# A change to a kernel

A Trainium2 kernel in raw Bass. Each change is traced through the code before it is run; then its result is given, and at the end why.

## The inputs

From the reference program:

~~~python
D_MODEL = 1024
BATCH = 1
SEQ = 256
DEPTH = 2
D_FF = 2816
EPS = 1e-6
NSA_HEADS = 8
NSA_KV_GROUPS = 2
HEAD_DIM = 64
NSA_WIDTH = NSA_HEADS * HEAD_DIM
KV_WIDTH = NSA_KV_GROUPS * HEAD_DIM
CMP_BLOCK = 32
CMP_STRIDE = 16
CMP_HIDDEN = 128
SLC_BLOCK = 64
RATIO = SLC_BLOCK // CMP_STRIDE
SLC_TOP_N = 16
WINDOW = 512
Q_BLOCK = 128
FORCE_BONUS = 1e4
CONV_WIDTH = 512
CONV_K = 3
IN_SIZES = (NSA_WIDTH, 3 * NSA_HEADS, KV_WIDTH, KV_WIDTH, KV_WIDTH, KV_WIDTH,
            KV_WIDTH, KV_WIDTH, CONV_WIDTH, CONV_WIDTH, CONV_WIDTH)
IN_COLS = sum(IN_SIZES)
IN_SPLITS = tuple(int(s) for s in np.cumsum(IN_SIZES)[:-1])
MIX_OUT = NSA_WIDTH + CONV_WIDTH
RWKV_HEAD = 64
RWKV_HEADS = D_MODEL // RWKV_HEAD
DECAY_LORA = 64
AAA_LORA = 64
GATE_LORA = 128
LNX_EPS = 64e-5
CHUNK = 64
N_MIXERS = 2
FOX_HEADS = 16
FOX_HEAD_DIM = D_MODEL // FOX_HEADS
HGRN_EXPAND = 128
HGRN_HEADS = D_MODEL // HGRN_EXPAND
HGRN_HEAD_DIM = HGRN_EXPAND
N_FOX = (DEPTH + 1) // 2
def setup_inputs(seed=0):
    out = dict(first_inputs(seed))
    for name, value in second_inputs(seed + 1).items():
        if name != "x":
            out[name + "_2"] = value
    return out
def setup_inputs(seed=0):
    import zlib
    import numpy as np
    out = dict(_drawn_inputs(seed))
    spreads = {}
    factors = {'l0_cmp_pe_k': 8.0,
     'l1_w_dec1': 8.0,
     'l1_w_dec2': 8.0,
     'l1_ffn2_post_g': 2.978,
     'hgrn_gnorm_2': 51.713,
     'l1_lnx_b': 2.917}
    for name, (base, spread) in spreads.items():
        noise = np.random.default_rng([zlib.crc32(name.encode()), seed]).standard_normal(out[name].shape)
        drawn = base * np.exp(spread * noise) if base else spread * noise
        out[name] = __import__('jax').numpy.asarray(drawn.astype(out[name].dtype))
    for name, factor in factors.items():
        out[name] = (out[name] * factor).astype(out[name].dtype)
    return out
~~~

## The kernel

This version passes the check below. Parts that the changes do not touch are left out, as marked.

~~~python
from contextlib import ExitStack
import concourse.bass as bass
from concourse import mybir
F32 = mybir.dt.float32
F32R = mybir.dt.float32r
BF16 = mybir.dt.bfloat16
U32 = mybir.dt.uint32
ALU = mybir.AluOpType
ACT = mybir.ActivationFunctionType
AX_X = mybir.AxisListType.X
P = 128
SEQ = 256
D = 1024
KT = D // P
TT = SEQ // P
D_FF = 2816
SLAB = 2048
COLS = SLAB // KT
RING = 3
AHEAD = RING - 1
STEPS = D_FF // COLS
EPS = 1e-6
LNX_EPS = 64e-5
BIG = 1e32
STOP = 10
N_CONSTS = 5
MASKS_MADE = 43
SUBLAYERS = [("ffn", 3 * STEPS, 1), ("nsa", 17, 3), ("ffn", 3 * STEPS, 1), ("ffn", 3 * STEPS, 1), ("rwkv", 16, 3),
             ("ffn", 3 * STEPS, 1), ("fox", 16, 1), ("ffn", 3 * STEPS, 1), ("hgrn", 20, 1), ("ffn", 3 * STEPS, 1)]
def vector_names():
    names = []
    for ffn in ("l0_ffn1", "l0_ffn2", "l1_ffn1", "l1_ffn2"):
        names += [ffn + "_pre_g", ffn + "_post_g"]
# ... lines 34 to 51 left out
def build(nc, xT_dram, slabs_dram, vec_dram, small_dram, yT_dram, n_slabs):
    ctx = ExitStack()
    with ctx:
        def sb(name, shape, dt=F32):
            return ctx.enter_context(nc.sbuf_tensor(name, shape, dt))
        def sem(name):
            return ctx.enter_context(nc.semaphore(name))
        X = sb("residual", [P, KT, SEQ])
        RAW = sb("slab_raw", [P, RING, SLAB])
        HI = sb("slab_hi", [P, RING, SLAB], F32R)
        LO = sb("slab_lo", [P, RING, SLAB], F32R)
        XH = sb("operand_hi", [P, KT, SEQ], F32R)
        XL = sb("operand_lo", [P, KT, SEQ], F32R)
        MH = sb("mixed_hi", [P, KT, SEQ], F32R)
        ML = sb("mixed_lo", [P, KT, SEQ], F32R)
        SQ = sb("squares", [P, KT, SEQ])
        RSTD = sb("rstd_pre", [P, SEQ])
# ... lines 69 to 75 stand in the diff
        ZERO = sb("zeros", [P, 512], BF16)
        IDENT = sb("identity", [P, P])
        LMASK = sb("level_masks", [P, 7, 2, P], BF16)
        CARRY = sb("carry", [P, SEQ])
# ... lines 80 to 85 stand in the diff
        hi_ready = sem("hi_ready")
        lo_ready = sem("lo_ready")
        products_done = sem("products_done")
        consts_loaded = sem("consts_loaded")
# ... lines 90 to 95 stand in the diff
        xh_ready = sem("operand_hi_ready")
        xl_ready = sem("operand_lo_ready")
        ysq_ready = sem("squares_post_ready")
        yms_ready = sem("mean_post_ready")
        std_ready, ystd_ready = sem("std_pre_ready"), sem("std_post_ready")
        dve_order = sem("vector_order")
# ... lines 102 to 111 left out
        def slab(ring, n):
            return ring[:, n % RING, :].rearrange("p (k n) -> p k n", k=KT)
# ... lines 114 to 118 left out
            def after(self, instruction):
                self.n += 1
                instruction.then_inc(self.semaphore, 1)
                self.engine.wait_ge(self.semaphore, self.n)
        def split_hi(act, n, i=0):
            act.wait_ge(raw_loaded[n % RING], (i + n // RING) * 16 + 16)
            if n >= RING:
                act.wait_ge(products_done, i * RING + n - RING + 1)
            act.activation(HI[:, n % RING, :], RAW[:, n % RING, :], ACT.Copy).then_inc(hi_ready, 1)
        def split_lo(dve, n, i=0):
            dve.wait_ge(hi_ready, i * RING + n + 1)
            dve.tensor_tensor(LO[:, n % RING, :], RAW[:, n % RING, :], HI[:, n % RING, :].bitcast(F32),
                              ALU.subtract).then_inc(lo_ready, 1)
# ... lines 132 to 137 left out
        def product(pe, out, w, x, start, stop):
            pe.matmul(out, w[0], x[0], start=start, stop=False, skip_group_check=True)
# ... lines 140 to 150 stand in the diff
            act.wait_ge(ms_ready, s + 1)
            act.activation(STD[:, 0, :], MS_PRE, ACT.Sqrt, bias=EPSILON[:, 0:1]).then_inc(std_ready, 1)
# ... lines 153 to 178 stand in the diff
        def two(ap):
            return ap.rearrange("p (h t) -> p h t", h=2)
        def ffn_act(act, s, f, n0, op, col):
            for k in range(KT):
                act.wait_ge(x_ready, KT * s + k + 1)
# ... lines 184 to 189 stand in the diff
                act.activation(SILU, GS, ACT.Silu).then_inc(silu_ready, 1)
            def hidden_hi(j):
                act.wait_ge(hidden_ready, j + STEPS * f + 1)
                act.activation(HH, two(HID), ACT.Copy).then_inc(hh_ready, 1)
# ... lines 194 to 196 left out
            def step(n, j, i=0):
# ... lines 198 to 200 left out
                act.wait_ge(products_done, i * RING + n + 3)
                hidden_hi(j)
            with act.Fori(0, STEPS - 2) as i:
                step(n0 + 2, i + 1, i)
            step(n0 + 3 * STEPS - 4, STEPS - 1)
            turn_hi(act, n0 + 3 * STEPS - 1)
# ... lines 207 to 216 stand in the diff
                dve.wait_ge(products_done, i * RING + n + 1)
                dve.wait_ge(rstd_ready, s + 1)
                dve.tensor_tensor(two(GS), two(GATE), RSTD2, ALU.mult).then_inc(gate_taken, 1)
            def up_turn(n, j, i=0):
                turn_lo(dve, n, i)
                dve.wait_ge(products_done, i * RING + n + 1)
                dve.tensor_tensor(two(US), two(UP), RSTD2, ALU.mult).then_inc(up_taken, 1)
                dve.wait_ge(up_taken, j + STEPS * f + 1)
                dve.wait_ge(silu_ready, j + STEPS * f + 1)
                dve.tensor_tensor(HID, US, SILU, ALU.mult).then_inc(hidden_ready, 1)
            def hidden_lo(j):
                dve.wait_ge(hh_ready, j + STEPS * f + 1)
                dve.tensor_tensor(HL, two(HID), HH.bitcast(F32), ALU.subtract).then_inc(hl_ready, 1)
# ... lines 230 to 237 left out
            with dve.Fori(0, STEPS - 2) as i:
                step(n0 + 2, i + 1, i)
            step(n0 + 3 * STEPS - 4, STEPS - 1)
            turn_lo(dve, n0 + 3 * STEPS - 1)
            post_add(dve, order, s, post_col)
        def open_outputs(pe, s):
            for b in range(4):
# ... lines 245 to 257 stand in the diff
                for k in range(KT):
                    if op is not None and m == 0:
                        pe.wait_ge(xl_ready, KT * op + k + 1)
                    w = [slab(r, n)[:, k, m * P:(m + 1) * P] for r in (HI, LO)]
                    last = product(pe, bank[:, m * SEQ:(m + 1) * SEQ], w, (x[0][:, k, :], x[1][:, k, :]), k == 0, k == KT - 1)
# ... lines 263 to 270 stand in the diff
                column_products(pe, n0 + 2, GATE, i)
                pe.wait_ge(up_taken, i + STEPS * f + 1)
                column_products(pe, n0 + 3, UP, i)
# ... lines 274 to 281 stand in the diff
        QT = SCR[:, 2048:3072].rearrange("p (j t) -> p j t", j=4)
        KTB = SCR[:, 3072:4096].rearrange("p (b g t) -> p b g t", b=2, g=2)
        VB = SCR[:, 4096:4608].rearrange("p (b t c) -> p b t c", b=2, t=2)
        KV2 = SCR[:, 4608:5696].rearrange("p (v g t) -> p v g t", v=2, g=2)
        KV2H = MH[:].rearrange("p k t -> p (k t)")[:, 0:1088]
        KV2L = ML[:].rearrange("p k t -> p (k t)")[:, 0:1088]
        PEH = MH[:].rearrange("p k t -> p (k t)")[:, 1088:1152]
# ... lines 289 to 306 left out
        BANK = [PS[:, 4, :], PS[:, 5, :]]
        nsa_taken = sem("nsa_bank_taken")
        hn_ready = sem("normed_ready")
# ... lines 310 to 316 left out
        conv_in, conv_out, convh_ready, convl_ready = (sem("conv_" + x) for x in ("in", "out", "hi", "lo"))
        def mixer_operand_act(act, mixer, op):
# ... lines 319 to 333 stand in the diff
                    w = [slab(r, n)[:, k, cols[0]:cols[1]] for r in (HI, LO)]
                    xt = [y[:, k, t * P:(t + 1) * P] for y in x]
                    last = product(pe, out[t], xt, w, k == 0, k == KT - 1)
            return last
        def nsa_pool(pool):
            for qt in range(TT):
                for part, (a, b, base, step) in enumerate([(0, 16, qt * P - 31, -16), (16, 272, qt * P, -1)]):
# ... lines 341 to 354 left out
            pool.memset(Z[:, :, 0:2], 0.0).then_inc(consts_made, 1)
        def nsa_act(act, order, s, n0, op, col):
# ... lines 357 to 359 left out
            act.activation(PEH, VEC[:, PE_COL:PE_COL + 64], ACT.Copy).then_inc(xh_ready, KT)
            act.wait_ge(gates_ready, 1)
            act.activation(GATES, PS[:, 7, 0:48], ACT.Sigmoid).then_inc(gates_taken, 1)
            for i in range(2):
                turn_hi(act, n0 + i)
                act.wait_ge(products_done, n0 + i + 1)
                act.activation(QT[:, 2 * i:2 * i + 2, :], two(BANK[i % 2]), ACT.Copy, scale=HD ** -0.5).then_inc(nsa_taken, 1)
            turn_hi(act, n0 + 2)
            act.wait_ge(consts_made, N_CONSTS)
            act.wait_ge(products_done, n0 + 3)
# ... lines 370 to 376 left out
            act.activation(KV2H, SCR[:, 4608:5696], ACT.Copy).then_inc(xh_ready, KT)
            for b in range(2):
                turn_hi(act, n0 + 3 + b)
                act.wait_ge(products_done, n0 + 4 + b)
                bank = BANK[(3 + b) % 2]
# ... lines 382 to 384 left out
                act.activation(VB[:, b, :, :], bank[:, SEQ:2 * SEQ].rearrange("p (t c) -> p t c", t=2), ACT.Copy).then_inc(nsa_taken, 1)
            for v in range(2):
                turn_hi(act, n0 + 5 + v)
                act.wait_ge(products_done, n0 + 6 + v)
                bank = BANK[(5 + v) % 2]
                order.after(act.activation(HB[:, 2 * v:2 * v + 2], bank[:, 32:34], ACT.Copy))
                act.activation(GELU[:, v, :], bank[:, 0:32], ACT.Gelu_apprx_tanh, bias=HB[:, 2 * v:2 * v + 1]).then_inc(nsa_taken, 1)
# ... lines 392 to 394 left out
            for c in range(2):
                for i, dst in enumerate((CC, CU, CB)):
                    turn_hi(act, n0 + 7 + 3 * c + i)
                    act.wait_ge(products_done, n0 + 8 + 3 * c + i)
# ... lines 399 to 403 left out
                act.activation(MH[:, 4 + 2 * c:6 + 2 * c, :], two(CB), ACT.Copy).then_inc(convh_ready, 1)
# ... lines 405 to 422 left out
            def out_hi(j):
                act.wait_ge(o_ready, 4 * j + 4)
                act.activation(MH[:, j, :], PS[:, 6 + j % 2, 0:SEQ], ACT.Copy).then_inc(oh_ready, 1)
# ... lines 426 to 435 left out
            post_squares(act, s, n0 + 17)
# ... lines 437 to 444 stand in the diff
            dve.tensor_tensor(PEL, VEC[:, PE_COL:PE_COL + 64], PEH.bitcast(F32), ALU.subtract).then_inc(xl_ready, KT)
            dve.wait_ge(xh_ready, KT * (op + 3))
            dve.tensor_tensor(KV2L, SCR[:, 4608:5696], KV2H.bitcast(F32), ALU.subtract).then_inc(xl_ready, KT)
            for i in range(3, 7):
                turn_lo(dve, n0 + i)
            for c in range(2):
# ... lines 451 to 465 left out
                dve.tensor_tensor(ML[:, 4 + 2 * c:6 + 2 * c, :], two(CB), MH[:, 4 + 2 * c:6 + 2 * c, :].bitcast(F32),
                                  ALU.subtract).then_inc(convl_ready, 1)
            def bias(u):
# ... lines 469 to 474 left out
                bank = 2 * (u % 2)
                dve.scalar_tensor_tensor(SB[:, u % 2, 0:16 + nk], DIST[:, qt, 0:16 + nk], slope, PS[:, bank, 0:16 + nk],
                                         ALU.mult, ALU.add)
                dve.scalar_tensor_tensor(SB[:, u % 2, 16 + nk:16 + 2 * nk], DIST[:, qt, 16:16 + nk], slope,
                                         PS[:, bank + 1, 0:nk], ALU.mult, ALU.add).then_inc(biased, 1)
# ... lines 480 to 501 left out
            def out_lo(j):
                dve.wait_ge(oh_ready, j + 1)
                dve.tensor_tensor(ML[:, j, :], PS[:, 6 + j % 2, 0:SEQ], MH[:, j, :].bitcast(F32), ALU.subtract).then_inc(ol_ready, 1)
# ... lines 505 to 516 left out
            for i in range(4):
                turn_lo(dve, n0 + 13 + i)
# ... lines 519 to 524 stand in the diff
            for t in range(TT):
                for k in range(KT):
                    pe.wait_ge(hn_ready, k + 1)
# ... lines 528 to 535 stand in the diff
                n, bank = n0 + 3 + b, BANK[(3 + b) % 2]
                pe.wait_ge(nsa_taken, 2 + b)
                pe.wait_ge(lo_ready, n + 1)
                for k in range(KT):
                    product(pe, bank[:, 0:SEQ], [slab(r, n)[:, k, 0:P] for r in (HI, LO)], (XH[:, k, :], XL[:, k, :]),
                            k == 0, k == KT - 1)
                last = token_products(pe, n, [bank[:, SEQ + P * t:SEQ + P * (t + 1)] for t in range(TT)], (P, 2 * P))
                last.then_inc(products_done, 1)
            kh = KV2H.rearrange("p (v g t) -> p v g t", v=2, g=2)
            kl = KV2L.rearrange("p (v g t) -> p v g t", v=2, g=2)
            pe.wait_ge(xl_ready, KT * (op + 3))
            pe.wait_ge(gates_taken, 1)
            for v, name in enumerate(("w2_k", "w2_v")):
                n, bank = n0 + 5 + v, BANK[(5 + v) % 2]
                pe.wait_ge(nsa_taken, 4 + v)
                pe.wait_ge(lo_ready, n + 1)
# ... lines 552 to 558 left out
                last.then_inc(products_done, 1)
# ... lines 560 to 576 left out
            def scores(u):
# ... lines 578 to 581 left out
                bank = 2 * (u % 2)
# ... lines 583 to 585 left out
                pe.matmul(PS[:, bank + 1, 0:nk], q, KTB[a:a + HD, 1, g, 0:nk], start=True, stop=True).then_inc(scores_ready, 1)
# ... lines 587 to 620 left out
            open_outputs(pe, s)
            pe.wait_ge(convl_ready, 2)
# ... lines 623 to 630 stand in the diff
        XX = SCR[:, 2048:4096].rearrange("p (k t) -> p k t", k=KT)
        XI = [SCR[:, 4096 + 2048 * i:6144 + 2048 * i].rearrange("p (k t) -> p k t", k=KT) for i in range(2)]
        XI.append(SQ)
# ... lines 634 to 670 left out
        def rwkv_pool(pool):
            pool.memset(MASK2[:], 1.0).then_inc(pool_order, 1)
            pool.wait_ge(pool_order, 12)
            for w in range(2):
                v = MASK2[:, P * w:P * (w + 1)]
                pool.affine_select(out=v, in_=v, compare_op=ALU.is_ge, fill=0.0, base=w - 1, pattern=[[1, P]],
                                   channel_multiplier=-1).then_inc(consts_made, 1)
        def rwkv_act(act, order, s, n0, op, col):
            pre_squares(act, s)
            pre_std(act, s)
            def operand(i, hi):
                for k in range(KT):
                    act.wait_ge(rk_x, KT * i + k + 1)
                    act.activation(hi[:, k, :], XI[(0, 1, None, None, 2)[i]][:, k, :], ACT.Copy).then_inc(xh_ready, 1)
            def take(i):
                turn_hi(act, n0 + i)
                act.wait_ge(products_done, n0 + i + 1)
                bank = two(BANK[i % 2])
# ... lines 689 to 716 left out
            act.activation(RN, RN, ACT.Sqrt).then_inc(rk_n2root, 1)
            def factors(j, part):
                if part == 0:
# ... lines 720 to 722 left out
                    act.activation(S_T, PS[:, 6, SEQ:2 * SEQ], ACT.Sigmoid, bias=VEC[:, w0:w0 + 1]).then_inc(ew_act.semaphore, 1)
# ... lines 724 to 742 left out
            def outputs(j):
# ... lines 744 to 749 left out
                act.activation(RVR[:, 4:8], RVR[:, 0:4], ACT.Sqrt, scale=1.0 / HD, bias=EPSILON[:, 1:2]).then_inc(po_act.semaphore, 1)
                act.wait_ge(po_dve.semaphore, po_dve.at(j, "output"))
                act.activation(MH[:, j, :], FO, ACT.Copy).then_inc(po_act.semaphore, 1)
# ... lines 753 to 761 left out
        def rwkv_dve(dve, order, s, n0, op, col, post_col):
            pre_rstd(dve, s)
            mixer_norm_dve(dve, s, 1, col)
            dve.wait_ge(hn_ready, KT * 2)
            order.after(dve.tensor_tensor(XX[:, :, 1:SEQ], HN[:, :, 0:SEQ - 1], HN[:, :, 1:SEQ], ALU.subtract))
            order.after(dve.tensor_scalar(XX[:, :, 0:1], HN[:, :, 0:1], -1.0, None, ALU.mult))
            def mix(i, mu, out):
                for k in range(KT):
                    c = COL["mu%d" % mu] + k
                    dve.scalar_tensor_tensor(out[:, k, :], XX[:, k, :], VEC[:, c:c + 1], HN[:, k, :], ALU.mult,
                                             ALU.add).then_inc(rk_x, 1)
            def lo(i, x, hi, out):
                for k in range(KT):
                    dve.wait_ge(xh_ready, KT * (op + i) + k + 1)
                    dve.tensor_tensor(out[:, k, :], x[:, k, :], hi[:, k, :].bitcast(F32), ALU.subtract).then_inc(xl_ready, 1)
# ... lines 777 to 781 left out
            dve.wait_ge(xl_ready, KT * (op + 1))
            mix(2, 1, XI[0])
            turn_lo(dve, n0 + 1)
            dve.wait_ge(xl_ready, KT * (op + 2))
# ... lines 786 to 806 left out
            def factors(j, part):
                if part == 0:
# ... lines 809 to 814 left out
                    dve.tensor_tensor(EX, D_T, S_T, ALU.subtract).then_inc(ew_dve.semaphore, 1)
# ... lines 816 to 853 left out
            def outputs(j):
# ... lines 855 to 880 left out
                dve.tensor_tensor(ML[:, j, :], FO, MH[:, j, :].bitcast(F32), ALU.subtract).then_inc(po_dve.semaphore, 1)
# ... lines 882 to 889 left out
        def rwkv_pe(pe, s, n0, op):
# ... lines 891 to 899 left out
            for i in range(12):
# ... lines 901 to 907 left out
                else:
                    pe.wait_ge(xl_ready, KT * (op + 3))
                    pe.wait_ge(lo_ready, n0 + i + 1)
                    out = [BANK[i % 2][:, SEQ * t:SEQ * (t + 1)] for t in range(TT)]
                    token_products(pe, n0 + i, out, (0, COLS)).then_inc(products_done, 1)
# ... lines 913 to 923 left out
            pe.wait_ge(x_ready, KT * (s + 1))
# ... lines 925 to 938 left out
            def inverse(j):
# ... lines 940 to 958 left out
                for l in range(1, TOPS):
                    for c in range(2):
                        if l == 1:
                            pe.wait_ge(in_dve.semaphore, in_dve.at(j, "first"))
# ... lines 963 to 976 left out
            def outputs(j):
# ... lines 978 to 1010 left out
                pe.wait_ge(po_dve.semaphore, po_dve.at(j, "normed"))
# ... lines 1012 to 1020 left out
            pe.wait_ge(po_dve.semaphore, po_dve.at(NJ - 1, "output"))
# ... lines 1022 to 1029 stand in the diff
        FV = SCR[:, 6144:8192].rearrange("p (t c) -> p t c", t=2)
        FS = SCR[:, 8192:8704].rearrange("p (b s) -> p b s", b=2)
# ... lines 1032 to 1040 left out
        def fox_pool(pool):
            pool.memset(CAUSAL[:], 0.0).then_inc(pool_order, 1)
            pool.wait_ge(pool_order, 11)
            pool.affine_select(out=CAUSAL[:, P:2 * P], in_=CAUSAL[:, P:2 * P], compare_op=ALU.is_ge, fill=-1e30, base=0,
                               pattern=[[-1, P]], channel_multiplier=1).then_inc(consts_made, 1)
        def fox_act(act, order, s, n0, op, col):
# ... lines 1047 to 1052 left out
            for i in range(12):
                turn_hi(act, n0 + i)
                act.wait_ge(products_done, n0 + i + 1)
                bank = two(BANK[i % 2])
# ... lines 1057 to 1076 left out
            def out_hi(j):
                act.wait_ge(fo_ready, 4 * j + 4)
                act.activation(MH[:, j, :], PS[:, 6 + j % 2, 0:SEQ], ACT.Copy).then_inc(foh_ready, 1)
# ... lines 1080 to 1088 left out
                turn_hi(act, n0 + 12 + i)
            post_squares(act, s, n0 + 16)
# ... lines 1091 to 1098 stand in the diff
            dve.scalar_tensor_tensor(F_L, F_Z, -1.0, F_Z, ALU.mult, ALU.max).then_inc(forget_abs, 1)
            dve.wait_ge(forget_ln, 1)
            order.after(dve.scalar_tensor_tensor(F_Z, F_Z, 0.0, F_L, ALU.min, ALU.subtract))
            order.after(dve.tensor_tensor_scan(F_NEGC, F_ONES, F_Z, 0.0, ALU.mult, ALU.add))
# ... lines 1103 to 1120 left out
            def out_lo(j):
                dve.wait_ge(foh_ready, j + 1)
                dve.tensor_tensor(ML[:, j, :], PS[:, 6 + j % 2, 0:SEQ], MH[:, j, :].bitcast(F32), ALU.subtract).then_inc(fol_ready, 1)
# ... lines 1124 to 1134 left out
        def fox_pe(pe, s, n0, op):
            pre_mean(pe, s)
            f_cols = SMALLW[:, SMALL["f"][0]:SMALL["f"][0] + KT * 16].rearrange("p (k n) -> p k n", k=KT)
            for k in range(KT):
# ... lines 1139 to 1149 stand in the diff
                    token_products(pe, n0 + i, out, (0, COLS)).then_inc(products_done, 1)
            pe.wait_ge(fox_taken, 12)
            pe.wait_ge(forget_done, 1)
            pe.wait_ge(x_ready, KT * (s + 1))
# ... lines 1154 to 1188 left out
            pe.wait_ge(fpt_taken, 32)
# ... lines 1190 to 1197 stand in the diff
        GQ, GK, GB, GV = (SCR[:, 4096 + 2048 * i:6144 + 2048 * i] for i in range(4))
        FREE = SMALL["dec1"][0]
        GA = SMALLW[:, FREE:FREE + 2048]
        GX = SMALLW[:, FREE + 2048:FREE + 3072]
        GR = SMALLW[:, FREE + 4224:FREE + 4240]
        LB = SMALLW[:, FREE + 4240:FREE + 4304].rearrange("p (a k) -> p a k", a=8)
# ... lines 1204 to 1209 left out
        grs_ready, grb_ready, grb_taken, gn_ready, gnh_ready, gnl_ready = (
            sem("hgrn_" + x) for x in ("rstd", "rstd_wide", "rstd_taken", "normed", "normed_hi", "normed_lo"))
        def hgrn_act(act, order, s, n0, op, col):
# ... lines 1213 to 1217 left out
            def take(i):
                turn_hi(act, n0 + i)
                act.wait_ge(products_done, n0 + i + 1)
                bank, c = BANK[i % 2], 512 * (i % 4)
# ... lines 1222 to 1246 left out
            for b in range(4):
                act.wait_ge(go_ready, b + 1)
                act.activation(WB[0][:, 512 * b:512 * (b + 1)], PS[:, 4 + b, :], ACT.Square).then_inc(gsq_ready, 1)
            act.wait_ge(gms_ready, 1)
            act.activation(GR, PS[:, 0, 0:16], ACT.Sqrt, bias=EPSILON[:, 0:1], scale=float(D // P)).then_inc(gstd_ready, 1)
# ... lines 1252 to 1254 left out
            for b in range(4):
                act.wait_ge(gn_ready, b + 1)
                act.activation(MH[:, 2 * b:2 * b + 2, :], two(WB[0][:, 512 * b:512 * (b + 1)]), ACT.Copy).then_inc(gnh_ready, 1)
            for i in range(4):
                turn_hi(act, n0 + 16 + i)
            post_squares(act, s, n0 + 20)
# ... lines 1261 to 1268 stand in the diff
            order.after(dve.tensor_tensor(LB[:, 3, :], LB[:, 3, :], VEC[:, c + 2 * KT:c + 3 * KT], ALU.max))
            for i in range(3):
                last = dve.tensor_tensor(LB[:, i, :], VEC[:, c + i * KT:c + (i + 1) * KT], LB[:, 3, :], ALU.subtract)
            last.then_inc(lb_sub, 1)
            dve.wait_ge(lb_exp, 1)
            order.after(dve.tensor_tensor(LB[:, 4, :], LB[:, 0, :], LB[:, 1, :], ALU.add))
# ... lines 1275 to 1293 left out
            def exponents(l):
# ... lines 1295 to 1302 left out
                dve.tensor_tensor(w[:, :, 0, :], edge, b[:, :, 0, :], ALU.subtract).then_inc(we_ready, 1)
# ... lines 1304 to 1336 left out
            for b in range(4):
# ... lines 1338 to 1343 left out
                dve.tensor_tensor(ML[:, 2 * b:2 * b + 2, :], two(WB[0][:, a]), MH[:, 2 * b:2 * b + 2, :].bitcast(F32),
                                  ALU.subtract).then_inc(gnl_ready, 1)
# ... lines 1346 to 1348 left out
        def hgrn_pe(pe, s, n0, op):
            pre_mean(pe, s)
            def project(i):
# ... lines 1352 to 1358 stand in the diff
                    token_products(pe, n0 + i, out, (0, COLS)).then_inc(products_done, 1)
            def level(l):
# ... lines 1361 to 1368 left out
                else:
                    for u in range(2 * GH):
                        h, t = u // 2, slice(P * (u % 2), P * (u % 2 + 1))
# ... lines 1372 to 1378 stand in the diff
            pe.wait_ge(x_ready, KT * (s + 1))
# ... lines 1380 to 1406 left out
            pe.wait_ge(grb_taken, 4)
# ... lines 1408 to 1415 stand in the diff
            n, op = n + slabs, op + operands
# ... lines 1417 to 1422 stand in the diff
            for n in range(RING):
                sp.dma_start(RAW[:, n, :], slabs_dram[n, :, :]).then_inc(raw_loaded[n], 16)
            with sp.Fori(0, n_slabs // RING - 1) as i:
                for u in range(RING):
                    sp.wait_ge(lo_ready, i * RING + u + 1)
                    sp.dma_start(RAW[:, u, :], slabs_dram[bass.ds(i * RING + RING + u, 1), :, :]
                                 .rearrange("n p c -> p (n c)")).then_inc(raw_loaded[u], 16)
            for n in range(n_slabs - n_slabs % RING, n_slabs):
                sp.wait_ge(lo_ready, n - RING + 1)
                sp.dma_start(RAW[:, n % RING, :], slabs_dram[n, :, :]).then_inc(raw_loaded[n % RING], 16)
            sp.wait_ge(x_ready, KT * (len(plan) + 1))
            sp.dma_start(yT_dram.rearrange("(k p) t -> p k t", p=P), X[:]).then_inc(stored, 16)
            sp.wait_ge(stored, 16)
        @block.gpsimd
        def _(pool):
# ... lines 1438 to 1441 left out
            pool.affine_select(out=IDENT[:], in_=IDENT[:], compare_op=ALU.not_equal, fill=1.0, base=0,
                               pattern=[[-1, P]], channel_multiplier=1).then_inc(consts_made, 1)
# ... lines 1444 to 1462 left out
        @block.scalar
# ... lines 1464 to 1472 stand in the diff
                    f = f_of[s]
                    ffn_act(act, s, f, n, op, ffn_cols[f][0])
                if kind == "nsa":
                    nsa_act(act, order, s, n, op, COL["l0_mix_pre_g"])
                if kind == "rwkv":
                    rwkv_act(act, order, s, n, op, COL["l1_mix_pre_g"])
                if kind == "fox":
                    fox_act(act, order, s, n, op, COL["gain00"])
                if kind == "hgrn":
                    hgrn_act(act, order, s, n, op, COL["gain10"])
# ... lines 1483 to 1500 stand in the diff
                    ffn_dve(dve, order, s, f, n, op, *ffn_cols[f])
                if kind == "nsa":
                    nsa_dve(dve, order, s, n, op, COL["l0_mix_pre_g"], COL["l0_mix_post_g"])
                if kind == "rwkv":
                    rwkv_dve(dve, order, s, n, op, COL["l1_mix_pre_g"], COL["l1_mix_post_g"])
                if kind == "fox":
                    fox_dve(dve, order, s, n, op, COL["gain00"], COL["gain01"])
                if kind == "hgrn":
# ... lines 1509 to 1515 stand in the diff
                if kind == "nsa":
                    nsa_pe(pe, s, n, op)
                if kind == "rwkv":
                    rwkv_pe(pe, s, n, op)
                if kind == "fox":
# ... lines 1521 to 1523 left out
def kernel(**inputs):
# ... lines 1525 to 1535 left out
    def ffn(gate, up, down):
# ... lines 1537 to 1614 left out
~~~

## The check

Each version is built for the chip and then run in the instruction-level simulator with its race detector on. The run must end, and the outputs must be finite and agree with the reference within bounds. A version can fail by a data race, a semaphore race, a deadlock, NaN or inf, wrong values, a read of memory that it has not written, or a refusal by the build. The simulator fills memory that was never written with NaN and refuses most reads of bytes that still belong to an earlier tile. The race detector takes semaphore waits and drains, with what follows from them, as order. Queue order serves between TensorE's matmuls and transposes, except in the row-tile case below; on another engine it does not order a compute instruction's write after an earlier compute instruction's read, whatever the distance. It also counts as data races, when nothing orders them, two engines on one PSUM bank and 32-partition quadrant, reads included; two matmuls from different row tiles of one tiling mode into one bank and quadrant; and two Pool instructions in which different Q7 cores both read or both write the same 16 partitions, the cores being counted from each operand's start partition. A wait on an engine's compute instruction covers its earlier compute instructions. Most reads of SBUF or PSUM bytes last written under another tensor's name are refused, padding included.

## Change 1, to the kernel above

~~~diff
--- before.py
+++ after.py
@@ -69,7 +69,7 @@
         RSTD_POST = sb("rstd_post", [P, SEQ])
         STD = sb("std", [P, 1, SEQ])
         EPSILON = sb("epsilons", [P, 2])
-        NORMED = sb("normed", [P, 2, SEQ])
+        TABLE = sb("table_preloads", [P, 40])
         VEC = sb("vectors", [P, VEC_COLS])
         SMALLW = sb("small_weights", [P, SMALL_COLS])
         MEAN = sb("mean_matrix", [P, P])
@@ -80,6 +80,7 @@
         SCR = sb("stage_scratch", [P, 13100])
         PS = ctx.enter_context(nc.psum_tensor("psum", [P, 8, 512], F32))
         ACC = PS[:, 0:4, :].rearrange("p b (h t) -> p (b h) t", h=2)
+        NORMED = SCR[:, 0:1024].rearrange("p (k t) -> p k t", k=4)
         GATE, UP = PS[:, 4, :], PS[:, 5, :]
         MS_PRE, MS_POST = PS[:, 6, 0:SEQ], PS[:, 7, 0:SEQ]
         raw_loaded = [sem("raw_loaded%d" % i) for i in range(RING)]
@@ -90,6 +91,8 @@
         consts_made = sem("consts_made")
         vec_ready = sem("vec_ready")
         x_ready = sem("x_ready")
+        outputs_done = sem("outputs_done")
+        small_loaded = sem("small_loaded")
         sq_ready = sem("squares_pre_ready")
         ms_ready = sem("mean_pre_ready")
         rstd_ready = sem("rstd_pre_ready")
@@ -140,11 +143,13 @@
             pe.matmul(out, w[0], x[1], start=False, stop=False, skip_group_check=True)
             return pe.matmul(out, w[1], x[0], start=False, stop=stop, skip_group_check=True)
         def pre_squares(act, s):
-            act.wait_ge(x_ready, KT * (s + 1))
-            act.activation(SQ[:], X[:], ACT.Square).then_inc(sq_ready, 1)
+            for b in range(4):
+                act.wait_ge(x_ready, KT * s + 2 * b + 2)
+                act.activation(SQ[:, 2 * b:2 * b + 2, :], X[:, 2 * b:2 * b + 2, :], ACT.Square).then_inc(sq_ready, 1)
         def pre_mean(pe, s):
-            pe.wait_ge(sq_ready, s + 1)
             for k in range(KT):
+                if k % 2 == 0:
+                    pe.wait_ge(sq_ready, 4 * s + k // 2 + 1)
                 last = pe.matmul(MS_PRE, MEAN[:], SQ[:, k, :], start=k == 0, stop=k == KT - 1)
             last.then_inc(ms_ready, 1)
         def pre_std(act, s):
@@ -153,26 +158,48 @@
         def pre_rstd(dve, s):
             dve.wait_ge(std_ready, s + 1)
             dve.reciprocal(RSTD[:], STD[:, 0, :]).then_inc(rstd_ready, 1)
+        def preload(act, function):
+            preloads[0] += 1
+            act.activation(TABLE[:, preloads[0] - 1:preloads[0]], EPSILON[:, 0:1], function)
+        preloads = [0]
         def post_squares(act, s, n_end):
-            act.wait_ge(products_done, n_end)
             for b in range(4):
+                if b < 3:
+                    act.wait_ge(outputs_done, 3 * s + b + 1)
+                else:
+                    act.wait_ge(products_done, n_end)
                 act.activation(SQ[:, 2 * b:2 * b + 2, :], ACC[:, 2 * b:2 * b + 2, :], ACT.Square).then_inc(ysq_ready, 1)
-        def post_mean(pe, s):
-            for k in range(KT):
-                if k % 2 == 0:
-                    pe.wait_ge(ysq_ready, 4 * s + k // 2 + 1)
+            preload(act, ACT.Sqrt)
+        def post_mean(pe, s, b):
+            pe.wait_ge(ysq_ready, 4 * s + b + 1)
+            for k in (2 * b, 2 * b + 1):
                 last = pe.matmul(MS_POST, MEAN[:], SQ[:, k, :], start=k == 0, stop=k == KT - 1)
-            last.then_inc(yms_ready, 1)
+            if b == 3:
+                last.then_inc(yms_ready, 1)
         def post_std(act, s):
             act.wait_ge(yms_ready, s + 1)
             act.activation(STD[:, 0, :], MS_POST, ACT.Sqrt, bias=EPSILON[:, 0:1]).then_inc(ystd_ready, 1)
         def post_add(dve, order, s, col):
             dve.wait_ge(ystd_ready, s + 1)
             order.after(dve.reciprocal(RSTD_POST[:], STD[:, 0, :]))
-            for k in range(KT):
-                order.after(dve.scalar_tensor_tensor(NORMED[:, k % 2, :], ACC[:, k, :], VEC[:, col + k:col + k + 1],
-                                                     RSTD_POST[:], ALU.mult, ALU.mult))
-                dve.tensor_tensor(X[:, k, :], X[:, k, :], NORMED[:, k % 2, :], ALU.add).then_inc(x_ready, 1)
+            first = order.n
+            for k in range(KT + 3):
+                if k < KT:
+                    if k >= 4:
+                        dve.wait_ge(x_ready, KT * (s + 1) + k - 3)
+                    dve.scalar_tensor_tensor(NORMED[:, k % 4, :], ACC[:, k, :], VEC[:, col + k:col + k + 1],
+                                             RSTD_POST[:], ALU.mult, ALU.mult).then_inc(dve_order, 1)
+                    order.n += 1
+                if 1 <= k <= KT:
+                    dve.wait_ge(dve_order, first + k)
+                    dve.tensor_tensor(X[:, k - 1, :], X[:, k - 1, :], NORMED[:, (k - 1) % 4, :], ALU.add).then_inc(x_ready, 1)
+                if k >= 3 and s + 1 in ffn_operand:
+                    ffn_lo(dve, *ffn_operand[s + 1], k - 3)
+        def ffn_lo(dve, op, col, k):
+            dve.wait_ge(xh_ready, KT * op + k + 1)
+            dve.wait_ge(x_ready, KT * sublayer_of[op] + k + 1)
+            dve.scalar_tensor_tensor(XL[:, k, :], X[:, k, :], VEC[:, col + k:col + k + 1], XH[:, k, :].bitcast(F32),
+                                     ALU.mult, ALU.subtract).then_inc(xl_ready, 1)
         HH, HL = MH[:, 0:2, :], ML[:, 0:2, :]
         GS, US, SILU, HID = (SCR[:, 512 * i:512 * (i + 1)] for i in range(4))
         RSTD2 = RSTD[:, None, :].to_broadcast([P, 2, SEQ])
@@ -184,6 +211,7 @@
                 act.activation(XH[:, k, :], X[:, k, :], ACT.Copy, scale=VEC[:, col + k:col + k + 1]).then_inc(xh_ready, 1)
             pre_squares(act, s)
             pre_std(act, s)
+            preload(act, ACT.Silu)
             def gate_turn(n, j, i=0):
                 turn_hi(act, n, i)
                 act.wait_ge(gate_taken, j + STEPS * f + 1)
@@ -207,10 +235,9 @@
             post_squares(act, s, n0 + 3 * STEPS)
             post_std(act, s)
         def ffn_dve(dve, order, s, f, n0, op, col, post_col):
-            for k in range(KT):
-                dve.wait_ge(xh_ready, KT * op + k + 1)
-                dve.scalar_tensor_tensor(XL[:, k, :], X[:, k, :], VEC[:, col + k:col + k + 1], XH[:, k, :].bitcast(F32),
-                                         ALU.mult, ALU.subtract).then_inc(xl_ready, 1)
+            if s == 0:
+                for k in range(KT):
+                    ffn_lo(dve, op, col, k)
             pre_rstd(dve, s)
             def gate_turn(n, j, i=0):
                 turn_lo(dve, n, i)
@@ -245,13 +272,31 @@
                 if b == 0 and s:
                     pe.wait_ge(x_ready, KT * (s + 1))
                 pe.matmul(PS[:, b, :], ZERO[:, 0:P], ZERO[:], start=True, stop=False, skip_group_check=True)
-        def row_products(pe, n, xh, xl, i=0, end=False):
+        def row_products(pe, n, xh, xl, i=0, end=None):
             pe.wait_ge(lo_ready, i * RING + n + 1)
             for m in range(KT):
                 for k in range(2):
                     w = [rows(r, n)[:, k, m * P:(m + 1) * P] for r in (HI, LO)]
-                    last = product(pe, ACC[:, m, :], w, (xh[:, k, :], xl[:, k, :]), False, end and k == 1)
-            last.then_inc(products_done, 1)
+                    last = product(pe, ACC[:, m, :], w, (xh[:, k, :], xl[:, k, :]), False, end is not None and k == 1)
+                if m == KT - 1:
+                    last.then_inc(products_done, 1)
+                elif end is not None and m % 2:
+                    last.then_inc(outputs_done, 1)
+                if end is not None and m in (3, 5, 7):
+                    post_mean(pe, end, (m - 3) // 2)
+            if end is not None:
+                post_mean(pe, end, 3)
+        def opening_products(pe, n, op):
+            pe.wait_ge(lo_ready, n + 2)
+            for k in range(KT):
+                pe.wait_ge(xl_ready, KT * op + k + 1)
+                for u, bank in enumerate((GATE, UP)):
+                    for m in range(2):
+                        w = [slab(r, n + u)[:, k, m * P:(m + 1) * P] for r in (HI, LO)]
+                        last = product(pe, bank[:, m * SEQ:(m + 1) * SEQ], w, (XH[:, k, :], XL[:, k, :]),
+                                       k == 0 and m == 0, k == KT - 1)
+                    if k == KT - 1:
+                        last.then_inc(products_done, 1)
         def column_products(pe, n, bank, i=0, op=None, x=(XH, XL), tiles=2):
             pe.wait_ge(lo_ready, i * RING + n + 1)
             for m in range(2):
@@ -263,8 +308,7 @@
             last.then_inc(products_done, 1)
         def ffn_pe(pe, s, f, n0, op):
             open_outputs(pe, s)
-            column_products(pe, n0, GATE, op=op)
-            column_products(pe, n0 + 1, UP)
+            opening_products(pe, n0, op)
             pre_mean(pe, s)
             with pe.Fori(0, STEPS - 1) as i:
                 pe.wait_ge(gate_taken, i + STEPS * f + 1)
@@ -274,8 +318,7 @@
                 pe.wait_ge(hl_ready, i + STEPS * f + 1)
                 row_products(pe, n0 + 4, HH, HL, i)
             pe.wait_ge(hl_ready, STEPS * (f + 1))
-            row_products(pe, n0 + 3 * STEPS - 1, HH, HL, end=True)
-            post_mean(pe, s)
+            row_products(pe, n0 + 3 * STEPS - 1, HH, HL, end=s)
         N_H, N_G, HD, N_CMP = 8, 2, 64, 16
         UNITS = [(j, qt, hh) for j in range(4) for qt in range(TT) for hh in range(2)]
         HN = SCR[:, 0:2048].rearrange("p (k t) -> p k t", k=KT)
@@ -319,15 +362,16 @@
             for k in range(KT):
                 act.wait_ge(hn_ready, KT * mixer + k + 1)
                 act.activation(XH[:, k, :], HN[:, k, :], ACT.Copy).then_inc(xh_ready, 1)
-        def mixer_norm_dve(dve, s, mixer, col):
+        def mixer_norm_dve(dve, s, mixer, col, op=None):
             dve.wait_ge(rstd_ready, s + 1)
-            for k in range(KT):
-                dve.scalar_tensor_tensor(HN[:, k, :], X[:, k, :], VEC[:, col + k:col + k + 1], RSTD[:],
-                                         ALU.mult, ALU.mult).then_inc(hn_ready, 1)
-        def mixer_operand_dve(dve, op):
-            for k in range(KT):
-                dve.wait_ge(xh_ready, KT * op + k + 1)
-                dve.tensor_tensor(XL[:, k, :], HN[:, k, :], XH[:, k, :].bitcast(F32), ALU.subtract).then_inc(xl_ready, 1)
+            for k in range(KT + 2):
+                if k < KT:
+                    dve.scalar_tensor_tensor(HN[:, k, :], X[:, k, :], VEC[:, col + k:col + k + 1], RSTD[:],
+                                             ALU.mult, ALU.mult).then_inc(hn_ready, 1)
+                if k >= 2 and op is not None:
+                    dve.wait_ge(xh_ready, KT * op + k - 1)
+                    dve.tensor_tensor(XL[:, k - 2, :], HN[:, k - 2, :], XH[:, k - 2, :].bitcast(F32),
+                                      ALU.subtract).then_inc(xl_ready, 1)
         def token_products(pe, n, out, cols, x=(XH, XL)):
             for t in range(TT):
                 for k in range(KT):
@@ -437,8 +481,7 @@
             post_std(act, s)
         def nsa_dve(dve, order, s, n0, op, col, post_col):
             pre_rstd(dve, s)
-            mixer_norm_dve(dve, s, 0, col)
-            mixer_operand_dve(dve, op)
+            mixer_norm_dve(dve, s, 0, col, op)
             for i in range(3):
                 turn_lo(dve, n0 + i)
             dve.wait_ge(xh_ready, KT * (op + 2))
@@ -519,6 +562,8 @@
             post_add(dve, order, s, post_col)
         def nsa_pe(pe, s, n0, op):
             pre_mean(pe, s)
+            pe.wait_ge(small_loaded, 16)
+            pe.wait_ge(consts_made, N_CONSTS)
             g_cols = SMALLW[:, SMALL["g"][0]:SMALL["g"][0] + KT * 24].rearrange("p (k n) -> p k n", k=KT)
             if s:
                 pe.wait_ge(x_ready, KT * (s + 1))
@@ -528,8 +573,7 @@
                     last = pe.matmul(PS[:, 7, 24 * t:24 * t + 24], HN[:, k, t * P:(t + 1) * P], g_cols[:, k, :],
                                      start=k == 0, stop=k == KT - 1)
             last.then_inc(gates_ready, 1)
-            column_products(pe, n0, BANK[0], op=op)
-            column_products(pe, n0 + 1, BANK[1])
+            opening_products(pe, n0, op)
             pe.wait_ge(nsa_taken, 1)
             column_products(pe, n0 + 2, BANK[0])
             for b in range(2):
@@ -623,8 +667,7 @@
             for i in range(4):
                 if i < 2:
                     pe.wait_ge(ol_ready, 2 * i + 2)
-                row_products(pe, n0 + 13 + i, MH[:, 2 * i:2 * i + 2, :], ML[:, 2 * i:2 * i + 2, :], end=i == 3)
-            post_mean(pe, s)
+                row_products(pe, n0 + 13 + i, MH[:, 2 * i:2 * i + 2, :], ML[:, 2 * i:2 * i + 2, :], end=s if i == 3 else None)
         DECAY = 2.718281828459045 ** -0.5
         NJ, TOPS = KT, 7
         V0 = SCR[:, 0:2048].rearrange("p (c n) -> p c n", c=2)
@@ -1022,8 +1065,7 @@
             open_outputs(pe, s)
             for i in range(4):
                 pe.wait_ge(po_dve.semaphore, po_dve.at(2 * i + 1, "lo"))
-                row_products(pe, n0 + 12 + i, MH[:, 2 * i:2 * i + 2, :], ML[:, 2 * i:2 * i + 2, :], end=i == 3)
-            post_mean(pe, s)
+                row_products(pe, n0 + 12 + i, MH[:, 2 * i:2 * i + 2, :], ML[:, 2 * i:2 * i + 2, :], end=s if i == 3 else None)
         F_UNITS = [(j, qt, hh) for j in range(8) for qt in range(TT) for hh in range(2)]
         FQ = SCR[:, 2048:4096].rearrange("p (j t) -> p j t", j=8)
         FK = SCR[:, 4096:6144].rearrange("p (j t) -> p j t", j=8)
@@ -1091,8 +1133,7 @@
             post_std(act, s)
         def fox_dve(dve, order, s, n0, op, col, post_col):
             pre_rstd(dve, s)
-            mixer_norm_dve(dve, s, 2, col)
-            mixer_operand_dve(dve, op)
+            mixer_norm_dve(dve, s, 2, col, op)
             order.after(dve.memset(F_ONES, 1.0))
             dve.wait_ge(forget_ready, 1)
             order.after(dve.tensor_scalar(F_Z, PS[0:16, 7, 0:SEQ], SMALLW[0:16, SMALL["b_f"][0]:SMALL["b_f"][0] + 1], None, ALU.add))
@@ -1139,11 +1180,12 @@
                 pe.wait_ge(hn_ready, KT * 2 + k + 1)
                 last = pe.matmul(PS[0:16, 7, 0:SEQ], f_cols[:, k, :], HN[:, k, :], start=k == 0, stop=k == KT - 1)
             last.then_inc(forget_ready, 1)
-            for i in range(12):
+            opening_products(pe, n0, op)
+            for i in range(2, 12):
                 if i >= 2:
                     pe.wait_ge(fox_taken, i - 1)
                 if i < 8:
-                    column_products(pe, n0 + i, BANK[i % 2], op=op if i == 0 else None)
+                    column_products(pe, n0 + i, BANK[i % 2])
                 else:
                     pe.wait_ge(lo_ready, n0 + i + 1)
                     out = [BANK[i % 2][:, SEQ * t:SEQ * (t + 1)] for t in range(TT)]
@@ -1190,8 +1232,7 @@
             open_outputs(pe, s)
             for i in range(4):
                 pe.wait_ge(fol_ready, 2 * i + 2)
-                row_products(pe, n0 + 12 + i, MH[:, 2 * i:2 * i + 2, :], ML[:, 2 * i:2 * i + 2, :], end=i == 3)
-            post_mean(pe, s)
+                row_products(pe, n0 + 12 + i, MH[:, 2 * i:2 * i + 2, :], ML[:, 2 * i:2 * i + 2, :], end=s if i == 3 else None)
         LEVELS = [0] + [1 << i for i in range(8)]
         GH = D // P
         WB = [SCR[:, 2048 * i:2048 * (i + 1)] for i in range(2)]
@@ -1261,8 +1302,7 @@
             post_std(act, s)
         def hgrn_dve(dve, order, s, n0, op, col, post_col):
             pre_rstd(dve, s)
-            mixer_norm_dve(dve, s, 3, col)
-            mixer_operand_dve(dve, op)
+            mixer_norm_dve(dve, s, 3, col, op)
             dve.wait_ge(x_ready, KT * (s + 1))
             c = COL["lb0"]
             order.after(dve.tensor_tensor(LB[:, 3, :], VEC[:, c:c + KT], VEC[:, c + KT:c + 2 * KT], ALU.max))
@@ -1352,7 +1392,7 @@
                 if i >= 2:
                     pe.wait_ge(hgrn_taken, i - 1)
                 if i < 8 or i >= 12:
-                    column_products(pe, n0 + i, BANK[i % 2], op=op if i == 0 else None)
+                    column_products(pe, n0 + i, BANK[i % 2])
                 else:
                     pe.wait_ge(lo_ready, n0 + i + 1)
                     out = [BANK[i % 2][:, SEQ * t:SEQ * (t + 1)] for t in range(TT)]
@@ -1372,7 +1412,8 @@
                         last = pe.matmul(PS[:, u // 4, P * (u % 4):P * (u % 4 + 1)], keys[:, h, t], queries[:, h, t],
                                          start=True, stop=True)
                 last.then_inc(ws_ready, 1)
-            for i in range(8):
+            opening_products(pe, n0, op)
+            for i in range(2, 8):
                 project(i)
             pe.wait_ge(hgrn_taken, 8)
             pe.wait_ge(keys_ready, 4)
@@ -1408,8 +1449,7 @@
             open_outputs(pe, s)
             for i in range(4):
                 pe.wait_ge(gnl_ready, i + 1)
-                row_products(pe, n0 + 16 + i, MH[:, 2 * i:2 * i + 2, :], ML[:, 2 * i:2 * i + 2, :], end=i == 3)
-            post_mean(pe, s)
+                row_products(pe, n0 + 16 + i, MH[:, 2 * i:2 * i + 2, :], ML[:, 2 * i:2 * i + 2, :], end=s if i == 3 else None)
         plan, n, op = [], 0, 0
         for s, (kind, slabs, operands) in enumerate(SUBLAYERS[:STOP]):
             plan.append((kind, s, n, op))
@@ -1417,6 +1457,8 @@
         ffns = ["l0_ffn1", "l0_ffn2", "l1_ffn1", "l1_ffn2", "gain02", "gain12"]
         ffn_cols = [(COL[f + "_pre_g"], COL[f + "_post_g"]) if "ffn" in f else (COL[f], COL[f] + KT) for f in ffns]
         f_of = {s: f for f, s in enumerate([0, 2, 3, 5, 7, 9])}
+        ffn_operand = {s: (op, ffn_cols[f_of[s]][0]) for kind, s, n, op in plan if kind == "ffn"}
+        sublayer_of = {op: s for kind, s, n, op in plan}
         block = ctx.enter_context(nc.Block())
         @block.sync
         def _(sp):
@@ -1464,9 +1506,9 @@
         def _(act):
             act.dma_start(X[:], xT_dram.rearrange("(k p) t -> p k t", p=P)).then_inc(consts_loaded, 16)
             act.dma_start(VEC[:], vec_dram).then_inc(consts_loaded, 16)
-            act.dma_start(SMALLW[:], small_dram).then_inc(consts_loaded, 16)
             for n in range(AHEAD):
                 split_hi(act, n)
+            act.dma_start(SMALLW[:], small_dram).then_inc(small_loaded, 16)
             order = Order(act, act_order)
             for kind, s, n, op in plan:
                 if kind == "ffn":
@@ -1483,18 +1525,18 @@
         @block.vector
         def _(dve):
             order = Order(dve, dve_order)
-            dve.wait_ge(consts_loaded, 48)
-            for f in range(4):
-                c = ffn_cols[f][1]
-                order.after(dve.tensor_scalar(VEC[:, c:c + KT], VEC[:, c:c + KT], 0.5, None, ALU.mult))
             dve.memset(EPSILON[:, 0:1], EPS)
             dve.memset(EPSILON[:, 1:2], LNX_EPS)
             order.after(dve.memset(HSEL[:], 0.0))
             dve.memset(HSEL[0:64, 0:1], 1.0)
             dve.memset(HSEL[64:P, 1:2], 1.0)
-            dve.memset(NORMED[:, 0, 0:1], 0.0).then_inc(x_ready, KT)
+            dve.wait_ge(consts_loaded, 32)
+            dve.memset(RSTD[:, 0:1], 0.0).then_inc(x_ready, KT)
             for n in range(AHEAD):
                 split_lo(dve, n)
+            for f in range(4):
+                c = ffn_cols[f][1]
+                order.after(dve.tensor_scalar(VEC[:, c:c + KT], VEC[:, c:c + KT], 0.5, None, ALU.mult))
             for kind, s, n, op in plan:
                 if kind == "ffn":
                     f = f_of[s]
@@ -1509,7 +1551,7 @@
                     hgrn_dve(dve, order, s, n, op, COL["gain10"], COL["gain11"])
         @block.tensor
         def _(pe):
-            pe.wait_ge(consts_made, N_CONSTS)
+            pe.wait_ge(consts_made, 1)
             for kind, s, n, op in plan:
                 if kind == "ffn":
                     ffn_pe(pe, s, f_of[s], n, op)
~~~

### Trace

1. Hunks in order.
 - `NORMED` (2048 B) becomes `TABLE` (160 B). `NORMED` is now `SCR[:, 0:1024]`, four slots.
 - New semaphores `outputs_done` and `small_loaded`.
 - `pre_squares` goes in four blocks, and `pre_mean` waits per block.
 - `preload` is added. `post_squares` and `post_mean` work per block, and `post_add` is pipelined and calls `ffn_lo`.
 - `row_products` gets `end=s`. `opening_products` interleaves banks 4 and 5.
 - `mixer_norm_dve` absorbs the XL loop. NSA, Fox and HGRN use the opening.
 - `SMALLW` gets its own semaphore, Vector start-up is reordered, and PE starts on `consts_made` 1.

2. `TABLE` indices. `preload` runs once per `post_squares` (10) and once per `ffn_act` (6), so columns 0 to 15 of 40 are used, each written once and never read. Its input `EPSILON[:, 0:1]` is a Vector memset issued before the RSTD memset that increments `x_ready` by 8. ScalarE has waited on `x_ready` in the first XH loop, which covers it. SBUF use shrinks.

3. Does `NORMED` overlay something live? Columns 0:1024 are `GS` and `US`. The last `US` read is the `HID` multiply with `hidden_ready`; ScalarE waits on that, Vector waits on `hh_ready`, and `ystd_ready` follows. The `GS` read is covered by `silu_ready`. In HGRN, `WB[0]` is read by ScalarE before `gnh_ready` and by Vector before `gnl_ready`; PE waits on `gnl_ready`, and `ystd_ready` comes after. RWKV and Fox close through `"lo"` and `fol_ready` alike. Nothing can persist there, since the FFN already writes 0:2048. The next `HN` or `GS` write follows `std_ready`, which needs every `x_ready` of the sublayer.

4. `post_add`, s=0, with x_ready at 8 and F = `first`.
 - k=0 writes slot 0 (order F+1).
 - k=1 writes slot 1, waits F+1, adds X[0] (x_ready 9).
 - k=3 writes slot 3, waits F+3, adds X[2].
 - k=4 waits `KT * (s + 1) + k - 3` = 9, so the X[0] add has read slot 0 before it is rewritten.
 - k=7 waits 12, which is X[3] added, slot 3 free.
 - k=8 waits F+8 and adds X[7] (16).
 - k=9 and 10 do only the lo part.

 `order.n` rises by 8, matching the eight increments, so later `order.after` calls stay aligned.

5. `ffn_lo` within it, s=1 to s=2: at k=3 it handles index 0, waiting `xh_ready` KT*op+1 and x_ready 17. Base is 16 and the X[0] add makes 17, already issued. ScalarE, past `post_std`, waits the same 17 and writes XH[0]. It does not need Vector to go further, so there is no cycle. At k=10 it handles index 7, x_ready 24, already issued. Old readers of XL and XH on PE precede `yms_ready`, hence `ystd_ready`. `ffn_operand` is hit for s+1 = 2, 3, 5, 7, 9; s=0 is handled in `ffn_dve`; s+1=10 is absent. Each FFN gets XL exactly once.

6. Last row slab, s=0.
 - m=1 increments `outputs_done` to 1, m=3 to 2, then `post_mean` b=0 waits `ysq_ready` 1, which needs only `outputs_done` 1.
 - m=5 makes 3, then b=1 waits 2.
 - m=7 increments `products_done`, then b=2 waits 3, then b=3 waits 4, fed by `products_done` n_end.

 Can ScalarE be stuck before `post_squares`? Its last `turn_hi` splits at most two slabs ahead, needing `products_done` up to the slab before the current one; that count is already met. No cycle.

7. PSUM collisions there: ScalarE reads bank b after m=2b+1 completes, while PE writes bank b+1 or later. `MS_POST` lies in bank 7. In NSA the bank 7 reads by `out_lo` precede `ol_ready` 4, awaited at i=1; Fox awaits `fol_ready` 8 before the last slab. `end is not None` treats s=0 correctly. The start at k=0 clears bits of bank 7 only, so ACC sums survive. SQ: PE's pre-mean reads precede `ms_ready`, which ScalarE awaited in `pre_std`.

8. `opening_products` bits: bank 4, k=0, m=0 starts and clears the whole bank's bits. m=1 at k=0 has start False, finds clear bits and overwrites columns 256:512, as the Trainium skill's page "PSUM — Partial Sum Buffer" gives for groups on disjoint columns. k=1 to 7 add. A start on m=1 would have wiped m=0's bits; `k == 0 and m == 0` avoids it. At k=7 u=0 increments after both bank 4 tiles, and only bank 5 is written afterwards, so the reader of bank 4 does not collide.

9. Does it deadlock on `lo_ready` n+2? The two initial splits supply 2 for n=0. Later, the previous sublayer's final `turn_lo(n0+32)` splits two ahead, which is the next n0+1, before `post_add` (by the AHEAD distance; the `turn_lo` body is left out). NSA's `n0 + 13 + i` reaches n0+16 likewise. The ring holds slabs n and n+1 plus one free slot. Fox and HGRN continue at i=2 with taken count 1, unchanged.

10. `pre_mean` may now start before the whole residual is done. It writes bank 6, whose old readers in mixers finished before the lo parts PE waited on; `post_add` reads banks 0 to 3. SQ writes follow `yms_ready`. STD: `ms_ready` needs all four square blocks, so x_ready, so the post reciprocal has read STD.

11. `mixer_norm_dve`: k=2 waits `xh_ready` KT*op+1 for index 0; k=9 waits KT*op+8 for index 7. ScalarE needs `hn_ready` index+1, issued earlier. `xh_ready` also orders Vector's own HN write before its read. RWKV passes `op` None, so XL is untouched.

12. Start-up. X and VEC are two DMAs awaited together at the full 32. The 0.5 scaling touches only post-gain columns, disjoint from ScalarE's pre-gain reads, and each scale is waited through `order.after`. The RSTD memset precedes `x_ready`, hence the later reciprocal. `SMALLW` is awaited by NSA's PE at 16 before `g_cols`; later printed readers follow PE's results. A left-out wait of `consts_loaded` at 48 would hang, but none is printed.

13. PE waits `consts_made` 1 and then reads `ZERO` and `MEAN`. The printed first candidate is IDENT's `affine_select`, and a wait covers earlier Pool instructions. The memsets of `ZERO` and `MEAN` are in left-out lines, either before it (1438 to 1441) or after. This cannot be settled from print. IDENT's own first use comes after NSA's wait for `N_CONSTS`.

14. Weighing: every printed ordering, count and bank closes. The riskiest new access is the reuse of `NORMED` slots in `SCR`, closed by `dve.wait_ge(x_ready, KT * (s + 1) + k - 3)`. What remains is the unseen placement of the `ZERO` and `MEAN` memsets against count 1, which would appear as a race or as a read of memory not yet written. The forecast is that the version passes.

Verdict before the run: it passes the check (chance of passing: 80 in 100).

### Result

The version passed the check.

## Why change 1 passed

A near version failed with a semaphore race:

~~~text
SemaphoreRace: The program ends on core 0 but no engine of the core is ordered after these semaphore increments. Wait for each on core 0 before the program ends (a plain Pool drain also waits for Pool's own DMAs):
  semaphore $111 small_loaded: Activation (I-194) (incremented it to 16)
~~~

From that version to this one:

~~~diff
--- before.py
+++ after.py
@@ -23,5 +23,5 @@
 LNX_EPS = 64e-5
 BIG = 1e32
-STOP = 1
+STOP = 10
 N_CONSTS = 5
 MASKS_MADE = 43
~~~

In the changed start-up, `SMALLW` leaves the shared `consts_loaded` count: Activation issues `act.dma_start(SMALLW[:], small_dram).then_inc(small_loaded, 16)`, and Vector's start-up waits only for `consts_loaded` 32. The only printed wait on the new semaphore is `pe.wait_ge(small_loaded, 16)` in `nsa_pe`. With `STOP = 10` the plan includes the NSA sublayer, so PE executes that wait before its products from `g_cols`. It orders the DMA both before the first printed use of the small weights and before the program's end.

The near version has `STOP = 1`. `SUBLAYERS[:STOP]` then holds one FFN, and `ffn_pe` has no such wait, while the DMA is still issued unconditionally. The message names exactly this: `small_loaded`, incremented to 16 by Activation (I-194), with no engine ordered after it at the end. The end-of-program rule comes from the message; the absence of the wait comes from the code.

Two other delicate places close in the code. Rewriting a `NORMED` slot follows `dve.wait_ge(x_ready, KT * (s + 1) + k - 3)`. In `opening_products`, the start flag `k == 0 and m == 0` clears each bank once; the PSUM page supports this for disjoint columns.

On a chip. No chip run of this version is shown, and a pass in the simulator leaves that open.

The trace in hindsight. The forecast was right. Steps 4, 8 and 12 carry the main reasons. Step 12 found NSA's wait at 16 but tested it only as cover for reads, not as the order that must follow the increment before the end.
Step 4, headed s=0, says "k=9 and 10 do only the lo part". For s=0, `s + 1 in ffn_operand` is false because sublayer 1 is NSA, so those trips emit nothing; step 5's list of 2, 3, 5, 7, 9 is right.
Steps 9, 10, 12 and 13 rest partly on left-out lines. The pass settles for the simulator the doubts about `consts_made` 1 with `ZERO` and `MEAN`, and about a left-out wait for `consts_loaded` 48.

To carry over. When a DMA moves from a shared semaphore to its own, check that every build of the plan that issues it also executes a wait for its full count, before the first reader and before the program ends.
